# A change to a kernel

A Trainium2 kernel in raw Bass. Each change is traced through the code before it is run; then its result is given, and at the end why.

## The inputs

From the reference program:

~~~python
D_MODEL = 2048
BATCH = 1
SEQ = 512
DEPTH = 1
DEC_BATCH = 8
DEC_SEQ = 1
PAST_LEN = 1024
PAGE_SIZE = 128
MIX_WIDTH = D_MODEL
HEAD_DIM = 128
SB_HEADS = (MIX_WIDTH // 2) // HEAD_DIM
CM_DIM = 128
CM_HEADS = (MIX_WIDTH - SB_HEADS * HEAD_DIM) // CM_DIM
SB_W = SB_HEADS * HEAD_DIM
CM_W = CM_HEADS * CM_DIM
IN_W = 3 * SB_W + 2 * CM_W
CHUNK = 128
Q_BLOCK = 128
D_FF = ((8 * D_MODEL // 3 + 255) // 256) * 256
PLE_DIM = 256
EPS = 1e-6
SB_SCALE = 1.0 / math.sqrt(HEAD_DIM)
SB_BIAS_MIN = 2.0
SB_BIAS_MAX = 8.0
kernel_name = "hymba_stickbreak_chunkmlp_decode_step"
_drawn_inputs = setup_inputs
def setup_inputs(seed: int = 0) -> dict:
    key = jax.random.key(seed)
    ks = jax.random.split(key, 32)
    n_pages = PAST_LEN // PAGE_SIZE
    n_used = DEC_BATCH * n_pages
    n_phys = n_used + max(1, n_used // 4)
    def nrm(k, shape, s):
        return jax.random.normal(k, shape, jnp.float32) * s
    def gain(k, shape):
        return 1.0 + 0.1 * jax.random.normal(k, shape, jnp.float32)
    page_table = jax.random.permutation(ks[4], n_phys)[:n_used].reshape(DEC_BATCH, n_pages).astype(jnp.int32)
    sb_bias = (-jnp.linspace(SB_BIAS_MIN, SB_BIAS_MAX, SB_HEADS, dtype=jnp.float32)[None, :]
               + nrm(ks[25], (DEPTH, SB_HEADS), 0.1))
    return {
        "x_prompt": nrm(ks[0], (BATCH, SEQ, D_MODEL), 1.0),
        "x_sample": nrm(ks[1], (DEC_BATCH, DEC_SEQ, D_MODEL), 1.0),
        "cache_k": nrm(ks[2], (DEPTH, n_phys, PAGE_SIZE, SB_HEADS, HEAD_DIM), 1.0),
        "cache_v": nrm(ks[3], (DEPTH, n_phys, PAGE_SIZE, SB_HEADS, HEAD_DIM), 1.0),
        "page_table": page_table,
        "p_prompt": nrm(ks[5], (DEPTH, BATCH, SEQ, PLE_DIM), 1.0),
        "p_sample": nrm(ks[6], (DEPTH, DEC_BATCH, DEC_SEQ, PLE_DIM), 1.0),
        "g_mix": gain(ks[7], (DEPTH, D_MODEL)),
        "w_in": nrm(ks[8], (DEPTH, D_MODEL, IN_W), D_MODEL ** -0.5),
        "g_q": gain(ks[9], (DEPTH, HEAD_DIM)),
        "g_k": gain(ks[10], (DEPTH, HEAD_DIM)),
        "sb_bias": sb_bias,
        "sgu_ln_g": gain(ks[11], (DEPTH, CM_HEADS, CM_DIM)),
        "sgu_ln_b": nrm(ks[12], (DEPTH, CM_HEADS, CM_DIM), 0.02),
        "w_s": nrm(ks[13], (DEPTH, CM_HEADS, CHUNK, CHUNK), CHUNK ** -0.5),
        "b_s": gain(ks[14], (DEPTH, CM_HEADS, CHUNK)),
        "g_out_sb": gain(ks[15], (DEPTH, SB_W)),
        "g_out_cm": gain(ks[16], (DEPTH, CM_W)),
        "w_out": nrm(ks[17], (DEPTH, MIX_WIDTH, D_MODEL), MIX_WIDTH ** -0.5),
        "g_ffn": gain(ks[18], (DEPTH, D_MODEL)),
        "w_gate": nrm(ks[19], (DEPTH, D_MODEL, D_FF), D_MODEL ** -0.5),
        "w_up": nrm(ks[20], (DEPTH, D_MODEL, D_FF), D_MODEL ** -0.5),
        "w_down": nrm(ks[21], (DEPTH, D_FF, D_MODEL), D_FF ** -0.5),
        "g_ple": gain(ks[22], (DEPTH, D_MODEL)),
        "w_ple_gate": nrm(ks[23], (DEPTH, D_MODEL, D_MODEL), D_MODEL ** -0.5),
        "w_ple_proj": nrm(ks[24], (DEPTH, PLE_DIM, D_MODEL), PLE_DIM ** -0.5),
    }
def setup_inputs(seed=0):
    import zlib
    import numpy as np
    out = dict(_drawn_inputs(seed))
    spreads = {}
    factors = {'sgu_ln_b': 2.908, 'g_ple': 4.359}
    for name, (base, spread) in spreads.items():
        noise = np.random.default_rng([zlib.crc32(name.encode()), seed]).standard_normal(out[name].shape)
        drawn = base * np.exp(spread * noise) if base else spread * noise
        out[name] = __import__('jax').numpy.asarray(drawn.astype(out[name].dtype))
    for name, factor in factors.items():
        out[name] = (out[name] * factor).astype(out[name].dtype)
    return out
~~~

## The kernel

This version passes the check below. Parts that the changes do not touch are left out, as marked.

~~~python
from collections import defaultdict, deque, namedtuple
from contextlib import ExitStack
import concourse.bass as bass
from concourse import mybir
F32 = mybir.dt.float32
F32R = mybir.dt.float32r
I32 = mybir.dt.int32
ALU = mybir.AluOpType
ACT = mybir.ActivationFunctionType
AXIS = mybir.AxisListType
P = 128
D_MODEL = 2048
PROMPT = 512
SAMPLES = 8
TOK = PROMPT + SAMPLES
HALF = TOK // 2
HEADS = 8
# ... lines 18 to 26 left out
U_MLP = HEADS
U_KV = U_MLP + 2 * HEADS
U_OUT = U_KV + 2 * HEADS
U_OUT_SB = U_OUT + 8
U_FFN = U_OUT_SB + 8
# ... lines 32 to 34 left out
U_PROJ = U_LAST_DOWN + FFN_GROUP
# ... lines 36 to 156 left out
    def scalar(u, added, slot, early=False):
# ... lines 158 to 164 left out
    scalar(19, 20, 1, early=True)
# ... lines 166 to 172 left out
    scalar(22, 23, 2, early=True)
# ... lines 174 to 179 left out
    for first, total, free in ((25, 2, 0), (29, 0, 2)):
# ... lines 181 to 192 left out
    scalar(34, 35, 1, early=True)
# ... lines 194 to 229 left out
def v_freed(i):
# ... lines 231 to 238 left out
    return page.add + (0.85 if page.add < U_OUT and (page.add % 2 or page.add < U_KV) else 0.5) + (0.08 if late else 0)
DIAG = lambda kb: slice(kb * P, (kb + 1) * P)
OFF = {0: 512, 1: 1024, 2: 896}
CELLS = 1280
# ... lines 243 to 251 left out
def build(nc, w_units, x_t, p_t, cache_k, cache_v, page_table, g_mix, g_out, g_ffn, g_ple, g_q, g_k,
# ... lines 253 to 257 left out
    with ExitStack() as ctx:
        def sb(name, shape, dt=F32, where=ctx):
            return where.enter_context(nc.sbuf_tensor(name, shape, dt))
        def sem(name):
            return ctx.enter_context(nc.semaphore(name))
        def operand(i, where):
            return [sb(f"op_{half}{i}", [P, GROUPS, HALF], F32R, where=where) for half in ("hi", "lo")]
        with ExitStack() as ffn:
            ops = {i: operand(i, ffn) for i in (0, 1, 2, 5)}
        with ExitStack() as projecting:
# ... lines 268 to 272 left out
        with ExitStack() as ffn:
# ... lines 274 to 279 left out
        with ExitStack() as early:
            k_ring = sb("k_ring", [P, RING, HEADS * P], where=early)
            q_rows = sb("q_rows", [P, HEADS * P], where=early)
            dot_s = sb("dot_s", [P, PAGES * HEADS], where=early)
            acc = sb("acc", [P, HEADS * P], where=early)
            v_ring = sb("v_ring", [P, RING, HEADS * P], where=early)
# ... lines 286 to 292 stand in the diff
            keep_s = sb("keep_s", [P, PAGES * HEADS], where=early)
            chunk_v = sb("chunk_v", [P, HEADS, SAMPLES], where=early)
        with ExitStack() as ffn:
            ops |= {i: operand(i, ffn) for i in (3, 4)}
        h = sb("h", [P, KT, TOK])
        H_KEYS, H_PAGES = 6, 12
        with ExitStack() as first:
            x_sq = sb("x_sq", [P, KT, TOK], where=first)
        with ExitStack() as early:
            q = sb("q", [P, HEADS, TOK], where=early)
            o_cm = sb("o_cm", [P, HEADS, TOK], where=early)
        with ExitStack() as building:
            f = sb("f", [P, KT, TOK], where=building)
        with ExitStack() as ffn:
            ops[6] = operand(6, ffn)
            with ExitStack() as downs:
                t13 = [sb(f"t13_{half}", [P, 2, 2, HALF], F32R, where=downs) for half in ("hi", "lo")]
                t24 = [sb(f"t24_{half}", [P, 2, 2, HALF], F32R, where=downs) for half in ("hi", "lo")]
# ... lines 311 to 317 stand in the diff
        gain_ffn = sb("gain_ffn", [P, KT])
        gain_ple = sb("gain_ple", [P, KT])
        table = sb("table", [1, N_PAGES], I32)
        with ExitStack() as mixer:
            sq = sb("sq", [P, TOK], where=mixer)
# ... lines 323 to 329 stand in the diff
            gain_q = sb("gain_q", [P, 1], where=mixer)
            gain_k = sb("gain_k", [P, 1], where=mixer)
            lng = sb("lng", [P, HEADS], where=mixer)
            lnb = sb("lnb", [P, HEADS], where=mixer)
            bias = sb("bias", [P, HEADS], where=mixer)
            w00 = sb("w00", [P, HEADS], where=mixer)
            dot_pad = sb("dot_pad", [P, 1], where=mixer)
            a_s = sb("a_s", [P, 3, PAGES * HEADS], where=mixer)
            y = sb("y", [P, 2, TOK], where=mixer)
            v_tok = sb("v_tok", [P, 4, P], where=mixer)
            with ExitStack() as mlp:
                vg = sb("vg", [P, TOK], where=mlp)
                ug = sb("ug", [P, TOK], where=mlp)
                w_mix = sb("w_mix", [P, HEADS, P], where=mlp)
# ... lines 344 to 350 stand in the diff
            part = sb("part", [P, 4, HALF], where=ffn)
            b2 = [sb(f"b2_{half}", [P, 2, 2, HALF], F32R, where=ffn) for half in ("hi", "lo")]
            b11 = [sb(f"b11_{half}", [P, 2, HALF], F32R, where=ffn) for half in ("hi", "lo")]
        with ExitStack() as late:
# ... lines 355 to 357 left out
            with ExitStack() as proj_in:
# ... lines 359 to 363 left out
        out_ps = ctx.enter_context(nc.psum_tensor("out_ps", [P, 4, 512], F32))
        pair_ps = ctx.enter_context(nc.psum_tensor("pair_ps", [P, 2, 512], F32))
        tok_mix = ctx.enter_context(nc.psum_tensor("tok_mix", [P, 2, 512], F32))
        tok_ps, mix_ps = tok_mix[:, 0, :], tok_mix[:, 1, :]
# ... lines 368 to 412 left out
        DOWN_BANKS = (bank_x, bank_z, bank_v, bank_x, bank_z, bank_y, bank_v)
# ... lines 414 to 417 left out
        pair_flat = pair_ps[:, :, :].rearrange("p a n -> p (a n)")
# ... lines 419 to 472 left out
        tok_read = sem("tok_read")
        mix_read = sem("mix_read")
        pair_read = sem("pair_read")
        r_done = sem("r_done")
# ... lines 477 to 483 stand in the diff
        masked = sem("masked")
        vec_step = sem("vec_step")
        p_lo_done = sem("p_lo_done")
        op_built = sem("op_built")
# ... lines 488 to 519 left out
        later_ready = sem("later_ready")
# ... lines 521 to 523 left out
        for u in range(U_OUT + 2):
            if u - 1 in SUM_END:
                tok_jobs.append(("later", u - 1))
            if U_MLP + 2 <= u <= U_KV and u % 2 == 0 or U_KV + 2 <= u <= U_OUT and u % 2 == 0:
                tok_jobs.append(("turn", u))
            if U_KV + 3 <= u <= U_OUT + 1 and u % 2 == 1:
# ... lines 530 to 535 left out
        def _(sp):
            def load_unit(u):
                if u >= 2:
                    sp.wait_ge(lo_done, 2 * u - 2)
                src = w_units[u] if u < U_FFN else w_units[U_PROJ + u - U_FFN]
                sp.dma_start(w_raw[:, u % 2, :], src).then_inc(w_in[u % 2], 16)
# ... lines 542 to 570 left out
            for dst, src in ((gain_out[:, :], g_out), (gain_ffn[:, :], g_ffn),
# ... lines 572 to 576 left out
                sp.dma_start(dst, src).then_inc(consts_in, 16)
# ... lines 578 to 580 left out
            for u in range(U_FFN):
# ... lines 582 to 591 left out
                if U_KV + 2 <= u <= U_OUT and u % 2 == 0:
# ... lines 593 to 595 left out
                    sp.wait_ge(out_read, U_KV + 2 * i + 2)
# ... lines 597 to 675 left out
        def _(pool):
            steps = [0]
            def chained(ins):
                steps[0] += 1
                ins.then_inc(pool_step, 1)
                pool.wait_ge(pool_step, steps[0])
            pool.memset(ones[:, :], 1.0).then_inc(ones_built, 1)
            pool.wait_ge(ones_built, 1)
# ... lines 684 to 690 stand in the diff
            chained(pool.affine_select(out=ident[:, :], in_=ones[:, :], compare_op=ALU.is_equal,
                                       fill=0.0, base=0, pattern=[[-1, P]], channel_multiplier=1))
            pool.memset(one[:, :], 1.0).then_inc(built, 1)
            pool.wait_ge(consts_in, CONSTS * 16)
            pool.affine_select(out=w_mix[:, :, :], in_=w_mix[:, :, :], compare_op=ALU.is_ge, fill=0.0,
                               base=0, pattern=[[0, HEADS], [1, P]], channel_multiplier=-1)\
                .then_inc(built, 1)
            def load_v(j):
                page = pool.value_load(table[0:1, j:j + 1], min_val=0, max_val=N_PHYS - 1)
                before, slot_of_v = v_before(j), V_PLAN[j].slot
                if before is None:
# ... lines 702 to 714 left out
            def add_squares(x, total, cols, done=pool_step):
                chained(pool.tensor_tensor(pool_sq[:, cols], x, x, ALU.mult))
                ins = pool.tensor_tensor(total[:, cols], total[:, cols], pool_sq[:, cols], ALU.add)
                if done is pool_step:
# ... lines 719 to 722 left out
            jobs = [(U_OUT + 0.45 if v_before(j) is None else v_freed(v_before(j)), "load", j)
                    for j in range(V_SLOTS, N_PAGES)]
            jobs += [(U_MLP + 3.5 + 2 * i, "mlp", i) for i in range(HEADS)]
            jobs += [(U_KV + 3.97 + 2 * i, "attention", i) for i in range(HEADS - 1)]
# ... lines 727 to 732 left out
            for _, kind, i in sorted(jobs):
# ... lines 734 to 738 left out
                else:
                    pool.wait_ge(tok_read, reads_before("av", U_KV + 3 + 2 * i) + 1)
# ... lines 741 to 749 left out
            pool.tensor_tensor(sb_r[:, PROMPT:TOK], sb_r[:, PROMPT:TOK], y[:, 0, 0:n], ALU.add).then_inc(sb_sum_done, 1)
# ... lines 751 to 790 left out
            for row, half in ((1, 1), (0, 1), (1, 0)):
                pool.dma_start(quarter(row, half), sums_of(q_dram), accum_op=ALU.add).then_inc(merged, 16)
# ... lines 793 to 795 left out
        def _(act):
# ... lines 797 to 799 left out
            def chained(ins):
                steps[0] += 1
                ins.then_inc(act_step, 1)
                act.wait_ge(act_step, steps[0])
            def high_w(u, j):
                cols = slice(j * 8 * P, (j + 1) * 8 * P)
                act.activation(w_hi[:, u % 2, cols], w_raw[:, u % 2, cols], ACT.Copy).then_inc(hi_done, 1)
# ... lines 807 to 812 left out
            def split(dst, src, gain):
                act.activation(dst, src, ACT.Copy, scale=gain).then_inc(x_hi_done, 1)
# ... lines 815 to 826 left out
            def square_head(n, src):
                if n:
                    act.wait_ge(norm_done, n)
                act.activation(sq[:, :], src, ACT.Square).then_inc(sq_done, 1)
            def logits(i):
# ... lines 832 to 834 left out
                chained(act.activation(z[:, 0:1024], pair_flat, ACT.Identity, bias=bias[:, i:i + 1],
                                       scale=SCALE))
                act.activation(z[:, 1024:CELLS], mix_ps[:, 0:CELLS - 1024], ACT.Identity,
                               bias=bias[:, i:i + 1], scale=SCALE).then_inc(z_done, 1)
            def take_turned(u):
# ... lines 840 to 845 stand in the diff
            def soften(jobs):
                for l, zz, _ in jobs:
                    chained(act.activation(l, zz, ACT.Abs))
                for l, _, _ in jobs:
# ... lines 850 to 860 left out
            def weigh_pages(u, n=None):
                pages = [j for j, page in enumerate(V_PLAN) if page.by == "scalar" and page.weigh == u]
                for j in pages if n is None else pages[n:n + 1]:
# ... lines 864 to 866 left out
                    for hd in range(HEADS):
                        values = v_slot(j)[:, hd * P:(hd + 1) * P]
                        at = pg * HEADS + hd
                        ins = act.activation(values, values, ACT.Copy, scale=a_s[:, b % 3, at:at + 1])
# ... lines 871 to 879 left out
            def weigh_residual(k):
# ... lines 881 to 884 left out
                act.activation(f[:, k, :], h[:, k, :], ACT.Copy, scale=gain_ffn[:, k:k + 1]).then_inc(f_done, 1)
# ... lines 886 to 912 left out
            for u in range(1, U_FFN):
# ... lines 914 to 934 left out
                elif u <= U_KV:
# ... lines 936 to 947 left out
                    if u == U_KV:
                        load_ln_exp()
                elif u < U_OUT and u % 2 == 1:
                    i = (u - U_KV - 1) // 2
# ... lines 952 to 966 left out
                elif u <= U_OUT:
                    i = (u - U_KV - 2) // 2
# ... lines 969 to 975 left out
                    soften([(soft[:, :], z[:, :], soft_done)] + sample_job(u))
                    if i:
                        act.wait_ge(av_ready, i)
                    else:
# ... lines 980 to 985 stand in the diff
                    act.activation(z[:, :], z[:, :], ACT.Exp).then_inc(a_done, 1)
                else:
                    split_w(u + 1)
                if u == U_OUT + 3:
# ... lines 990 to 995 stand in the diff
                        if k >= 2:
                            weigh_residual(k - 2)
                if u == U_OUT_SB + 2:
                    act.wait_ge(p_in, 16)
                    act.wait_ge(v_out, 16 * HEADS)
                    for k in range(2):
                        act.activation(p_hi[:, k, :], p_raw[:, k, :], ACT.Copy).then_inc(p_hi_done, 1)
# ... lines 1003 to 1013 left out
            def take_proj(n):
# ... lines 1015 to 1017 left out
                act.activation(halves(proj_stage[:, n % STAGES, :]), tile_ps(n), ACT.Copy).then_inc(proj_taken, 1)
            def high_op(i, g, src, built_at):
                act.wait_ge(op_built, built_at + g + 1)
                act.activation(ops[i][0][:, 4 * g:4 * g + 4, :], src, ACT.Copy).then_inc(op_hi_done, 1)
            def after_end(end):
                act.wait_ge(ended, end)
            def high(job, dst, src):
                act.wait_ge(ended, FREED[job])
                act.activation(dst, src, ACT.Copy).then_inc(hi_done, 1)
# ... lines 1027 to 1057 left out
            def copy_part(n, acc):
                act.activation(part[:, n, :], acc, ACT.Copy).then_inc(copied, 1)
            def pair_of_tiles(item, acc, begun=False):
# ... lines 1061 to 1063 left out
                if not begun:
# ... lines 1065 to 1074 left out
                    if building:
                        c = (v - 1) % 2
                        act.wait_ge(act_built, 4 * (v - 1) + 2)
                        act.activation(t13[0][:, :, c, :], halves(yg[:, 0, :]), ACT.Copy).then_inc(act_hi_done, 1)
# ... lines 1079 to 1082 left out
                    if building:
                        act.wait_ge(act_built, 4 * (v - 1) + 4)
                        act.activation(t24[0][:, :, c, :], yg[:, :, 0:HALF], ACT.Copy).then_inc(act_hi_done, 1)
# ... lines 1086 to 1097 left out
                if up:
                    act.wait_ge(up_done, v + 1)
                    c = v % 2
                    if v < BUILT_UPS:
                        act.activation(b11[0][:, c, :], yg[:, 0, 0:HALF], ACT.Copy).then_inc(act_hi_done, 1)
                        act.activation(b2[0][:, :, c, :], halves(yg[:, 1, :]), ACT.Copy).then_inc(act_hi_done, 1)
                    else:
                        act.activation(act_hi[:, 2 * c:2 * c + 2, :], yg[:, :, :], ACT.Copy).then_inc(act_hi_done, 1)
                else:
# ... lines 1107 to 1111 left out
                    act.activation(yg[:, 1, HALF:TOK], part[:, 2, :], ACT.Silu, scale=-1.0).then_inc(silu_done, 1)
            def down_tiles(item):
                for k in range(DOWN_JOBS):
                    u, i = k // UNIT_JOBS, DOWN_ORDER[k % UNIT_JOBS]
                    after_end(item.end + k + 1)
                    if i not in (5, 2):
# ... lines 1118 to 1123 left out
                        act.activation(stage(n), DOWN_BANKS[i], ACT.Copy).then_inc(copies_staged, 1)
# ... lines 1125 to 1220 left out
        def _(dve):
            count = {}
            def chained(ins, done=vec_step):
                count[done.name] = count.get(done.name, 0) + 1
                ins.then_inc(done, 1)
                dve.wait_ge(done, count[done.name])
            def low_w(u, j):
                dve.wait_ge(hi_done, 2 * u + j + 1)
                cols = slice(j * 8 * P, (j + 1) * 8 * P)
                dve.tensor_tensor(w_lo[:, u % 2, cols], w_raw[:, u % 2, cols], w_hi[:, u % 2, cols],
                                  ALU.subtract).then_inc(lo_done, 1)
            n_split = [0]
            def low_x(slot, src, gain):
                n_split[0] += 1
                dve.wait_ge(x_hi_done, n_split[0])
                dve.scalar_tensor_tensor(out=x_lo[:, slot, :], in0=src, scalar=gain, in1=x_hi[:, slot, :],
                                         op0=ALU.mult, op1=ALU.subtract).then_inc(x_lo_done, 1)
# ... lines 1238 to 1265 left out
            def keep_sample(b):
# ... lines 1267 to 1269 left out
                chained(dve.scalar_tensor_tensor(out=z_s[:, :], in0=z_s[:, :], scalar=0.0,
                                                 in1=soft_s[:, :], op0=ALU.min, op1=ALU.subtract))
# ... lines 1272 to 1274 left out
                for pg in range(PAGES - 3, -1, -1):
                    chained(dve.tensor_tensor(page(soft_s, pg), page(soft_s, pg + 1), page(keep_s, pg + 1),
                                              ALU.add), keep_s_done if pg == 0 else vec_step)
            def take_values(u):
                for n, (v_u, b) in enumerate(V_UNITS):
                    if v_u == u:
# ... lines 1281 to 1284 left out
                        else:
                            dve.wait_ge(v_read, n)
                            dve.tensor_tensor(sums, sums, o_s_ps(u, b), ALU.add).then_inc(v_read, 1)
            def weigh_page(j):
# ... lines 1289 to 1293 left out
                chained(dve.tensor_tensor(values, values, weights, ALU.mult), v_weighed)
            def add_page(j):
# ... lines 1296 to 1298 left out
                chained(dve.tensor_tensor(total, total, v_slot(j), ALU.add), v_added)
            def pages_of(u, early=False):
                for j, page in enumerate(V_PLAN):
                    if page.by == "vector" and page.weigh == u and not early:
                        weigh_page(j)
                    if page.add == u and page.early == early and not is_first(j):
                        add_page(j)
            def weigh_sample(b):
                dve.wait_ge(later_s_ready, b + 1)
                count[tok_read.name] = reads_before("later", SUM_END[b])
                chained(dve.tensor_tensor(z_s[:, :], z_s[:, :], tok_ps[:, 0:PAGES * HEADS], ALU.subtract),
                        tok_read)
                chained(dve.tensor_copy(dot_pad[:, :], z_s[:, 0:1]), arg_s_done)
            def diagonal(x):
                return x[:, 0:PROMPT].rearrange("p (c n) -> p c n", c=4)
            causal4 = causal[:, :].unsqueeze(1).to_broadcast([P, 4, P])
            def keep_head(i):
                dve.wait_ge(soft_done, i + 1)
                chained(dve.scalar_tensor_tensor(out=keep[:, :], in0=z[:, :], scalar=0.0, in1=soft[:, :],
# ... lines 1318 to 1328 stand in the diff
                chained(dve.tensor_tensor(z[:, 1024:CELLS], z[:, 1024:CELLS], mix_ps[:, 0:CELLS - 1024],
                                          ALU.subtract), arg_done)
            def mask_weights(i):
                dve.wait_ge(a_done, i + 1)
                chained(dve.tensor_tensor(diagonal(z), diagonal(z), causal4, ALU.mult), masked)
            def out_tile(n, r):
# ... lines 1335 to 1338 left out
                chained(dve.tensor_tensor(h[:, m, :], h[:, m, :], sq[:, :], ALU.add),
                        h_final if n >= KT else vec_step)
            dve.wait_ge(gain_in, 16)
            for k in range(KT):
                low_x(k, h[:, k, :], gain_mix[:, k:k + 1])
                if k == 0:
                    dve.wait_ge(first_hi_done, 1)
                    dve.tensor_tensor(w_lo[:, 0, 0:FIRST_COLS], w_raw[:, 0, 0:FIRST_COLS], w_hi[:, 0, 0:FIRST_COLS],
                                      ALU.subtract).then_inc(first_lo_done, 1)
                if k == 1:
                    dve.wait_ge(hi_done, 1)
                    dve.tensor_tensor(w_lo[:, 0, FIRST_COLS:8 * P], w_raw[:, 0, FIRST_COLS:8 * P],
                                      w_hi[:, 0, FIRST_COLS:8 * P], ALU.subtract).then_inc(lo_done, 1)
# ... lines 1352 to 1355 left out
            for k in range(2, KT, 2):
                dve.wait_ge(sq_done, k + 2)
                chained(dve.tensor_tensor(x_sq[:, 0:2, :], x_sq[:, 0:2, :], x_sq[:, k:k + 2, :], ALU.add))
            chained(dve.tensor_tensor(x_r[:, :], x_sq[:, 0, :], x_sq[:, 1, :], ALU.add), sum_done)
# ... lines 1360 to 1363 left out
            for u in range(1, U_FFN):
# ... lines 1365 to 1369 left out
                def score_next(early=False):
                    if pages and not (early and pages[0] % PAGES in (0, PAGES - 1)):
                        score_page(pages.pop(0))
                take_values(u - 1)
                if u <= U_OUT:
                    if t > U_KV and t % 2 == 1 and t > U_KV + 2:
                        dve.wait_ge(v_out, 16 * ((t - U_KV - 1) // 2))
# ... lines 1377 to 1421 left out
                elif u <= U_OUT and u % 2 == 0:
                    i = (u - U_KV - 2) // 2
# ... lines 1424 to 1443 left out
                if U_KV < u < U_OUT and u % 2 == 1:
                    i = (u - U_KV - 1) // 2
                    if u > U_KV + 1:
                        low_w(u + 1, 0)
                        low_w(u + 1, 1)
                    pages_of(u, early=True)
# ... lines 1450 to 1462 left out
                if u in SB_SPLITS:
                    for k in SB_SPLITS[u]:
                        low_x(k, q[:, k, :], gain_out[:, k:k + 1])
                if u in SUM_END and u <= U_KV:
# ... lines 1467 to 1472 stand in the diff
                    for k in range(2):
                        dve.wait_ge(p_hi_done, k + 1)
# ... lines 1475 to 1480 stand in the diff
            def low(job, src):
                dve.wait_ge(hi_done, JOB0 + job + 1)
                dve.tensor_tensor(slot(w_lo, job), src, slot(w_hi, job), ALU.subtract).then_inc(lo_done, 1)
            def low_blocks(job, src):
                dve.wait_ge(hi_done, JOB0 + job + 1)
                dve.tensor_tensor(as_blocks(slot(w_lo, job)), src, as_blocks(slot(w_hi, job)), ALU.subtract)\
# ... lines 1487 to 1489 left out
            def add_weights(dst, x, w, op=ALU.add):
                dve.tensor_tensor(dst, x, w, op).then_inc(w_summed, 1)
            def low_pair(item, k):
                src = {0: raw(item.loads), 3: raw(item.loads + 3), 4: raw(item.loads + 1),
                       6: raw(item.loads + 2)}
                low(item.jobs + k, src[k] if k in src else w_sum[:, :])
# ... lines 1496 to 1504 left out
            def down_sums(item, u, n):
                h0, total = item.loads + 2 * u, as_blocks(down_sum(u))
                if n == 0:
# ... lines 1508 to 1512 left out
                    add_weights(blocks_of(h0 + 1, 0), blocks_of(h0, 0), blocks_of(h0 + 1, 0), ALU.subtract)
                elif n == 1:
                    after_low(item.jobs + UNIT_JOBS * u + 2)
                    add_weights(total, total, blocks_of(h0, 0), ALU.subtract)
                else:
                    after_low(item.jobs + UNIT_JOBS * u + 4)
                    add_weights(total, blocks_of(h0, 1), total, ALU.subtract)
# ... lines 1520 to 1556 left out
            def join(dst, x, w):
                dve.tensor_tensor(dst, x, w, ALU.add).then_inc(joined, 1)
            def pair_of_tiles(item, after, acc, begun=False):
# ... lines 1560 to 1565 left out
                if building:
                    dve.wait_ge(act_hi_done, his + 1)
                    dve.tensor_tensor(b11[1][:, c, :], y11, b11[0][:, c, :], ALU.subtract).then_inc(act_lo_done, 1)
                    dve.wait_ge(act_lo_done, lows + 1)
                    dve.tensor_tensor(y11, y12, y11, ALU.subtract).then_inc(act_built, 1)
                    dve.wait_ge(act_built, built + 1)
                    dve.tensor_tensor(y12, y22, y12, ALU.subtract).then_inc(act_built, 1)
# ... lines 1573 to 1575 left out
                if not begun:
                    low_pair(item, 3)
                    last_sum(item)
                    if building:
# ... lines 1580 to 1583 left out
                        dve.tensor_tensor(y11, y22, y11, ALU.subtract).then_inc(act_built, 1)
                        dve.wait_ge(act_built, built + 3)
                        dve.tensor_tensor(y21, y21, y11, ALU.subtract).then_inc(act_built, 1)
# ... lines 1587 to 1608 left out
                if up:
                    dve.wait_ge(ended, item.end + 7)
                    dve.scalar_tensor_tensor(out=y21, in0=x_acc, scalar=-1.0, in1=y21,
                                             op0=ALU.mult, op1=ALU.mult).then_inc(up_read, 1)
                    dve.scalar_tensor_tensor(out=y22, in0=part[:, 2, :], scalar=-1.0, in1=y22,
                                             op0=ALU.mult, op1=ALU.mult).then_inc(up_done, 1)
                begin(after, 3)
                if up and v >= BUILT_UPS:
                    n = v % 2
                    dve.wait_ge(act_hi_done, 4 * BUILT_UPS + v - BUILT_UPS + 1)
                    dve.tensor_tensor(act_lo[:, 2 * n:2 * n + 2, :], yg[:, :, :], act_hi[:, 2 * n:2 * n + 2, :],
                                      ALU.subtract).then_inc(act_lo_done, 1)
            def add_outputs(item, u, n):
# ... lines 1622 to 1624 left out
                dve.tensor_tensor(stage(k), stage(k), (bank_y, bank_v)[n], ALU.add).then_inc(sums_staged, 1)
# ... lines 1626 to 1647 left out
            def scale_op(half_k, half_t, g):
                x = quad(half_k, half_t, g)
                r = h_r[:, half_t * HALF:(half_t + 1) * HALF].unsqueeze(1).to_broadcast([P, 4, HALF])
                dve.tensor_tensor(x, x, r, ALU.mult).then_inc(op_built, 1)
# ... lines 1652 to 1719 left out
            for j in range(2 * FFN_GROUP):
                for k in range(2 * j, 2 * j + 2):
# ... lines 1722 to 1724 left out
                    dve.tensor_tensor(halves(h[:, k, :]), halves(h[:, k, :]), last_ps(k), ALU.add).then_inc(taken, 1)
# ... lines 1726 to 1730 left out
            for m in range(KT - 1):
# ... lines 1732 to 1734 left out
                dve.tensor_tensor(halves(y_gate[:, :]), tile_ps(m), halves(h_r[:, :]), ALU.mult).then_inc(taken, 1)
# ... lines 1736 to 1739 left out
            for a in range(2):
                half = slice(a * HALF, (a + 1) * HALF)
                dve.wait_ge(ended, GATE.end + KT + a)
                dve.tensor_tensor(y_gate[:, half], tile_ps(KT - 1)[:, a, :], h_r[:, half], ALU.mult).then_inc(taken, 1)
# ... lines 1744 to 1747 left out
        def _(pe):
            def block_products(u, blk, t, hi, lo, first, last):
                cols = slice(blk * P, (blk + 1) * P)
                terms = ((w_hi, hi), (w_hi, lo), (w_lo, hi))
                for n, (w, x) in enumerate(terms):
                    for a in range(2):
                        mm = pe.matmul(out_ps[:, 2 * (t % 2) + a, 0:HALF], w[:, u % 2, cols],
                                       x[:, a * HALF:(a + 1) * HALF],
                                       start=first and n == 0, stop=last and n == len(terms) - 1)
                if last:
                    mm.then_inc(out_done, 1)
# ... lines 1759 to 1780 left out
            def sum_features(x, ready, done, reader):
                pe.wait_ge(ready, done)
                wait_free(pair_free, reader)
                for a in range(2):
                    mm = pe.matmul(pair_ps[:, a, 0:HALF], ones[:, :], x[:, a * HALF:(a + 1) * HALF],
                                   start=True, stop=True)
                return mm
            def sum_head(n):
                sum_features(sq, sq_done, X_SQUARES + n + 1, (ln_done, n + 1)).then_inc(ms_ready, 1)
            def turn(src, u, ready, done):
                pe.wait_ge(ready, done)
                pe.wait_ge(tok_read, reads_before("turn", u))
                for c in range(4):
                    mm = pe.transpose(tok_ps[:, c * P:(c + 1) * P], src[:, c * P:(c + 1) * P], ident[:, :])
                mm.then_inc(turned, 1)
            def mix(i):
# ... lines 1797 to 1799 left out
                for c in range(4):
                    mm = pe.matmul(mix_ps[:, c * P:(c + 1) * P], v_tok[:, c, :], w_mix[:, i, :],
                                   start=True, stop=True)
                mm.then_inc(mixed, 1)
            def scores(i):
# ... lines 1805 to 1807 left out
                for kb in range(4):
                    key = k_head[:, kb * P:(kb + 1) * P]
                    mm = pe.matmul(pair_flat[:, DIAG(kb)], key, q[:, i, kb * P:(kb + 1) * P],
                                   start=True, stop=True)
                for kb in range(3):
                    n = (3 - kb) * P
                    key = k_head[:, kb * P:(kb + 1) * P]
                    dst = mix_ps[:, 0:n] if kb == 1 else pair_flat[:, OFF[kb]:OFF[kb] + n]
# ... lines 1816 to 1837 stand in the diff
                for kb in range(4):
                    pe.matmul(tok_ps[:, DIAG(kb)], v_tok[:, kb, :], z[:, DIAG(kb)], start=kb == 0,
                              stop=False, skip_group_check=True)
                for kb in range(3):
                    n = (3 - kb) * P
                    mm = pe.matmul(tok_ps[:, PROMPT - n:PROMPT], v_tok[:, kb, :], z[:, OFF[kb]:OFF[kb] + n],
                                   start=False, stop=kb == 2, skip_group_check=True)
                mm.then_inc(av_ready, 1)
# ... lines 1846 to 1849 left out
            def weigh_values(j, u):
# ... lines 1851 to 1857 left out
                for hd in range(HEADS):
                    at = pg * HEADS + hd
                    mm = pe.matmul(o_s_ps(u, b)[:, hd:hd + 1], v_slot(j)[:, hd * P:(hd + 1) * P],
                                   a_s[:, b % 3, at:at + 1], start=False, stop=j == pages[-1],
                                   skip_group_check=True)
                mm.then_inc(v_used, 1)
            def sum_total(u, b):
# ... lines 1865 to 1867 left out
                for hd in range(HEADS):
                    mm = pe.matmul(o_s_ps(u, b)[:, hd:hd + 1], v_slot(first)[:, hd * P:(hd + 1) * P], ones[:, 0:1],
                                   start=False, stop=True, skip_group_check=True)
                mm.then_inc(total_used, 1)
            def sum_later_sample(b, u):
                pe.wait_ge(keep_s_done, b + 1)
                pe.wait_ge(tok_read, reads_before("later", u))
                n = (PAGES - 1) * HEADS
                pe.matmul(tok_ps[:, 0:PAGES * HEADS], later[:, :], keep_s[:, :], start=True, stop=False,
                          skip_group_check=True)
                pe.matmul(tok_ps[:, 0:n], ones[:, :], soft_s[:, 0:n], start=False, stop=True,
                          skip_group_check=True).then_inc(later_s_ready, 1)
# ... lines 1880 to 1883 left out
            for u in range(1, U_FFN):
# ... lines 1885 to 1928 left out
                elif u == U_MLP:
                    pe.wait_ge(norm_done, HEADS)
                    wait_free(pair_free, (pair_read, 1))
                    for hd in range(HEADS):
                        mm = pe.transpose(pair_flat[0:SAMPLES, hd * P:(hd + 1) * P], q[:, hd, PROMPT:TOK],
                                          ident[:, :])
                    mm.then_inc(q_rows_ready, 1)
# ... lines 1936 to 1945 left out
            def plain_block(job, b, tile, hi, lo, first, last):
                cols = slice(b * P, (b + 1) * P)
                w_h, w_l = slot(w_hi, job)[:, cols], slot(w_lo, job)[:, cols]
                for n, (w, x) in enumerate(((w_h, hi), (w_h, lo), (w_l, hi))):
                    for a in range(2):
                        mm = pe.matmul(tile[:, a, :], w, x[:, a * HALF:(a + 1) * HALF],
                                       start=first and n == 0, stop=last and n == 2)
                if last:
                    mm.then_inc(ended, 1)
            def product(item, k, acc, fresh):
# ... lines 1956 to 1958 left out
                for g in range(GROUPS):
# ... lines 1960 to 1963 left out
                    for n, (w, x) in enumerate(((w_h, hi), (w_h, lo), (w_l, hi))):
                        mm = pe.matmul(acc, w, x[:, g, :], start=fresh and g == 0 and n == 0,
                                       stop=g == GROUPS - 1 and n == 2, skip_group_check=True)
                mm.then_inc(ended, 1)
# ... lines 1968 to 1997 left out
            def down_tiles(item):
                pair0 = 4 * (item.n + 1)
                pe.wait_ge(act_lo_done, lows_of_up(2 * (item.n + 1)))
                for k in range(DOWN_JOBS):
# ... lines 2002 to 2025 left out
                    for a in range(2):
                        for c in range(2):
# ... lines 2028 to 2030 left out
                            for n, (w, x) in enumerate(((w_h, hi), (w_h, lo), (w_l, hi))):
                                mm = pe.matmul(DOWN_BANKS[i][:, a, :], w, x, start=fresh and c == 0 and n == 0,
                                               stop=c == 1 and n == 2, skip_group_check=True)
                    mm.then_inc(ended, 1)
            def sum_residual():
# ... lines 2036 to 2041 left out
                for a in range(2):
                    mm = pe.matmul(pair_ps[:, a, 0:HALF], ones[:, :], f[:, KT - 1, a * HALF:(a + 1) * HALF],
                                   start=False, stop=True)
                mm.then_inc(x_sum_ready, 1)
# ... lines 2046 to 2103 left out
            for a in range(2):
                for b in range(SLOTS):
# ... lines 2106 to 2110 left out
                    for n, (w, x) in enumerate(((w_h, x_hi), (w_h, x_lo), (w_l, x_hi))):
                        mm = pe.matmul(tile_ps(KT - 1)[:, a, :], w, x[:, k, half], start=b == 0 and n == 0,
                                       stop=b == SLOTS - 1 and n == 2)
                mm.then_inc(ended, 1)
# ... lines 2115 to 2183 left out
~~~

## The check

Each version is built for the chip and then run in the instruction-level simulator with its race detector on. The run must end, and the outputs must be finite and agree with the reference within bounds. A version can fail by a data race, a semaphore race, a deadlock, NaN or inf, wrong values, a read of memory that it has not written, or a refusal by the build. The simulator fills memory that was never written with NaN and refuses most reads of bytes that still belong to an earlier tile.

## Change 1, to the kernel above

~~~diff
--- before.py
+++ after.py
@@ -286,7 +286,9 @@
             sb("pad", [P, 32], where=early)
             with ExitStack() as before_keep:
                 k_third = sb("k_third", [P, HEADS * P], where=before_keep)
-            keep = sb("keep", [P, CELLS], where=early)
+            with ExitStack() as plain_keep:
+                keep = sb("keep", [P, CELLS], where=plain_keep)
+            keep_lo = sb("keep_lo", [P, CELLS], F32R, where=early)
             pool_sq = sb("pool_sq", [P, TOK], where=early)
             z_s = sb("z_s", [P, PAGES * HEADS], where=early)
             soft_s = sb("soft_s", [P, PAGES * HEADS], where=early)
@@ -311,7 +313,8 @@
             act_hi = sb("act_hi", [P, FFN_GROUP, TOK], F32R, where=ffn)
             act_lo = sb("act_lo", [P, FFN_GROUP, TOK], F32R, where=ffn)
         proj = sb("proj", [P, KT, TOK])
-        ones = sb("ones", [P, P])
+        ones_r = sb("ones_r", [P, P], F32R)
+        ones = ones_r[:, :].bitcast(F32)
         eps = sb("eps", [P, 1])
         one = sb("one", [P, 1])
         gain_out = sb("gain_out", [P, KT])
@@ -323,7 +326,8 @@
             sb_r = sb("sb_r", [P, TOK], where=mixer)
             cm_r = sb("cm_r", [P, TOK], where=mixer)
             x_r = sb("x_r", [P, TOK], where=mixer)
-            later = sb("later", [P, P], where=mixer)
+            later_r = sb("later_r", [P, P], F32R, where=mixer)
+            later = later_r[:, :].bitcast(F32)
             causal = sb("causal", [P, P], where=mixer)
             ident = sb("ident", [P, P], where=mixer)
             gain_mix = sb("gain_mix", [P, KT], where=mixer)
@@ -344,7 +348,9 @@
                 b_mix = sb("b_mix", [P, HEADS, P], where=mlp)
             k_head = sb("k_head", [P, TOK], where=mixer)
             z = sb("z", [P, CELLS], where=mixer)
-            soft = sb("soft", [P, CELLS], where=mixer)
+            with ExitStack() as softening:
+                soft = sb("soft", [P, CELLS], where=softening)
+            keep_hi = sb("keep_hi", [P, CELLS], F32R, where=mixer)
         with ExitStack() as ffn:
             staging = sb("staging", [P, STAGES, TOK], where=ffn)
             yg = sb("yg", [P, 2, TOK], where=ffn)
@@ -477,7 +483,9 @@
         cm_done = sem("cm_done")
         k_used = sem("k_used")
         z_s_done = sem("z_s_done")
-        keep_done = sem("keep_done")
+        keep_masked = sem("keep_masked")
+        keep_hi_done = sem("keep_hi_done")
+        keep_lo_done = sem("keep_lo_done")
         keep_s_done = sem("keep_s_done")
         arg_done = sem("arg_done")
         arg_s_done = sem("arg_s_done")
@@ -684,7 +692,7 @@
             chained(pool.memset(eps[:, :], EPS))
             chained(pool.memset(cm_r[:, :], 0.0))
             chained(pool.memset(sb_r[:, :], 0.0))
-            chained(pool.affine_select(out=later[:, :], in_=ones[:, :], compare_op=ALU.is_gt, fill=0.0,
+            chained(pool.affine_select(out=later_r[:, :], in_=ones[:, :], compare_op=ALU.is_gt, fill=0.0,
                                        base=0, pattern=[[-1, P]], channel_multiplier=1))
             chained(pool.affine_select(out=causal[:, :], in_=ones[:, :], compare_op=ALU.is_gt, fill=0.0,
                                        base=0, pattern=[[1, P]], channel_multiplier=-1))
@@ -840,6 +848,9 @@
                 act.wait_ge(turned, turns.index(u) + 1)
                 act.activation(v_tok[:, :, :].rearrange("p c n -> p (c n)"), tok_ps[:, :], ACT.Copy)\
                     .then_inc(tok_read, 1)
+            def high_keep(i):
+                act.wait_ge(keep_masked, i + 1)
+                act.activation(keep_hi[:, :], keep[:, :], ACT.Copy).then_inc(keep_hi_done, 1)
             def take_attention(i):
                 act.wait_ge(av_ready, i + 1)
                 act.activation(q[:, i, 0:PROMPT], tok_ps[:, :], ACT.Copy).then_inc(tok_read, 1)
@@ -980,6 +991,8 @@
                         act.wait_ge(mixed, HEADS)
                     take_turned(u)
                     weigh_pages(u)
+                    if u < U_OUT:
+                        high_keep(i)
                 elif u == U_OUT + 2:
                     split_w(u + 1)
                     act.wait_ge(arg_done, HEADS)
@@ -990,6 +1003,8 @@
                     take_attention(HEADS - 1)
                 if u > U_OUT:
                     weigh_pages(u)
+                if u == U_OUT + 1:
+                    high_keep(HEADS - 1)
                 if u > U_OUT_SB:
                     for k in range(2 * (u - U_OUT_SB - 1), 2 * (u - U_OUT_SB)):
                         square_residual(k)
@@ -1318,11 +1333,10 @@
                                                  op0=ALU.max, op1=ALU.add))
                 chained(dve.scalar_tensor_tensor(out=z[:, :], in0=z[:, :], scalar=0.0, in1=soft[:, :],
                                                  op0=ALU.min, op1=ALU.subtract))
-                chained(dve.tensor_tensor(diagonal(keep), diagonal(keep), causal4, ALU.mult))
-                chained(dve.tensor_tensor(soft[:, 0:P], keep[:, DIAG(3)], keep[:, 896:1024], ALU.add))
-                chained(dve.tensor_tensor(soft[:, P:2 * P], keep[:, DIAG(2)], keep[:, 1024:1152], ALU.add))
-                chained(dve.tensor_tensor(soft[:, 2 * P:3 * P], soft[:, 0:P], keep[:, 1152:1280], ALU.add),
-                        keep_done)
+                chained(dve.tensor_tensor(diagonal(keep), diagonal(keep), causal4, ALU.mult), keep_masked)
+            def low_keep(i):
+                dve.wait_ge(keep_hi_done, i + 1)
+                chained(dve.tensor_tensor(keep_lo[:, :], keep[:, :], keep_hi[:, :], ALU.subtract), keep_lo_done)
             def exponents(i):
                 dve.wait_ge(later_ready, i + 1)
                 chained(dve.tensor_tensor(z[:, 0:1024], z[:, 0:1024], pair_flat, ALU.subtract), pair_read)
@@ -1467,6 +1481,8 @@
                     keep_sample(SUM_END.index(u))
                 while pages:
                     score_next()
+                if U_KV < u < U_OUT and u % 2 == 0:
+                    low_keep((u - U_KV - 2) // 2)
                 if u % 2 or u <= U_KV or u >= U_OUT:
                     pages_of(u)
                 if u == U_OUT_SB + 2:
@@ -1475,6 +1491,8 @@
                         dve.tensor_tensor(p_lo[:, k, :], p_raw[:, k, :], p_hi[:, k, :], ALU.subtract)\
                             .then_inc(p_lo_done, 1)
                 if u >= U_OUT:
+                    if u == U_OUT + 1:
+                        low_keep(HEADS - 1)
                     out_tile(2 * (u - U_OUT), cm_r if u < U_OUT_SB else sb_r)
             low_w(U_FFN + 1, 0)
             out_tile(2 * KT - 1, sb_r)
@@ -1816,22 +1834,33 @@
                     mm = pe.matmul(dst, key, q[:, i, PROMPT - n:PROMPT], start=True, stop=True)
                 mm.then_inc(z_ready, 1)
             def sum_later(i):
-                pe.wait_ge(keep_done, i + 1)
                 wait_free(pair_free, (pair_read, i + 2))
                 wait_free(mix_free, (arg_done, i + 1))
-                pe.matmul(pair_flat[:, 0:512], later[:, :], keep[:, 0:512], start=True, stop=True)
-                pe.matmul(pair_flat[:, 512:1024], later[:, :], keep[:, 512:1024], start=True, stop=False,
-                          skip_group_check=True)
-                for col, src in ((512, keep[:, DIAG(1)]), (640, soft[:, P:2 * P]),
-                                 (768, soft[:, 2 * P:3 * P]), (896, keep[:, DIAG(3)])):
-                    pe.matmul(pair_flat[:, col:col + P], ones[:, :], src, start=False, stop=col == 896,
+                for part in (keep_hi, keep_lo):
+                    first, last = part is keep_hi, part is keep_lo
+                    if first:
+                        pe.wait_ge(keep_hi_done, i + 1)
+                    else:
+                        pe.wait_ge(keep_lo_done, i + 1)
+                    pe.matmul(pair_flat[:, 0:512], later_r[:, :], part[:, 0:512], start=first, stop=last,
                               skip_group_check=True)
-                pe.matmul(mix_ps[:, 0:256], later[:, :], keep[:, 1024:CELLS], start=True, stop=False,
-                          skip_group_check=True)
-                pe.matmul(mix_ps[:, 0:P], ones[:, :], keep[:, DIAG(2)], start=False, stop=False,
-                          skip_group_check=True)
-                pe.matmul(mix_ps[:, P:2 * P], ones[:, :], soft[:, 0:P], start=False, stop=True,
-                          skip_group_check=True).then_inc(later_ready, 1)
+                    pe.matmul(pair_flat[:, 512:1024], later_r[:, :], part[:, 512:1024], start=first, stop=False,
+                              skip_group_check=True)
+                    pe.matmul(mix_ps[:, 0:256], later_r[:, :], part[:, 1024:CELLS], start=first, stop=False,
+                              skip_group_check=True)
+                    pe.matmul(pair_flat[:, 512:896], ones_r[:, :], part[:, 128:512], start=False, stop=False,
+                              skip_group_check=True)
+                    pe.matmul(pair_flat[:, 896:1024], ones_r[:, :], part[:, DIAG(3)], start=False, stop=False,
+                              skip_group_check=True)
+                    pe.matmul(pair_flat[:, 640:896], ones_r[:, :], part[:, 1024:CELLS], start=False, stop=False,
+                              skip_group_check=True)
+                    pe.matmul(pair_flat[:, 768:896], ones_r[:, :], part[:, 896:1024], start=False, stop=last,
+                              skip_group_check=True)
+                    pe.matmul(mix_ps[:, 0:256], ones_r[:, :], part[:, 256:512], start=False, stop=False,
+                              skip_group_check=True)
+                    mm = pe.matmul(mix_ps[:, P:2 * P], ones_r[:, :], part[:, 896:1024], start=False, stop=last,
+                                   skip_group_check=True)
+                mm.then_inc(later_ready, 1)
             def attend(i, u):
                 pe.wait_ge(masked, i + 1)
                 pe.wait_ge(tok_read, reads_before("av", u))
~~~

### Trace

1. The hunks in order.
- `keep` moves into `plain_keep`, which closes at once. `keep_lo` (F32R, `[P, CELLS]`) follows it.
- `ones` and `later` become F32 bitcasts of `ones_r` and `later_r`.
- `soft` moves into `softening`, and `keep_hi` (F32R) follows it.
- Semaphore `keep_done` goes. `keep_masked`, `keep_hi_done` and `keep_lo_done` come.
- Pool's `affine_select` writes `later_r`.
- ACT gains `high_keep`, called at even attention units below `U_OUT` and at `U_OUT + 1`.
- DVE loses three sums into `soft` and gains `low_keep`.
- PE's `sum_later` is rewritten over `pair_flat` (two banks) and `mix_ps` (one bank).

2. SBUF layout. Closing `plain_keep` frees 1280 * 4 = 5120 bytes, and `keep_lo` takes 5120 bytes at the same place. The later names `pool_sq`, `z_s` and `soft_s` keep their addresses. `keep_hi` lies over `soft` in the same way. `ones_r` and `later_r` have the old sizes, so there is no growth. `k_third` already shared the start of `keep`, and the first writer of `keep` itself is still `keep_head`.

3. Does `keep_hi` destroy `soft` while it is needed? For head 0, `keep_head(0)` waits `soft_done >= 1`. Two chained `scalar_tensor_tensor` instructions then read `soft`, and the chained mask increments `keep_masked` to 1. ACT waits `keep_masked >= 1` before writing `keep_hi`. Each DVE read of `soft` had its completion waited for before the mask was issued. The three removed sums were the only later printed readers of `soft`. That write is ordered.

4. Does `keep_lo` overwrite `keep` too soon? `low_keep(0)` waits `keep_hi_done >= 1`, so ACT has finished reading `keep`. The subtract has equal input and output addresses and one element order. It is a `tensor_tensor`, which the Trainium skill's VectorE page excludes from the 2-port modes that split an operand into halves. Its output is F32R from an F32 and an F32R input, the form used for `w_lo`. Head 7 counts the same way: `keep_masked` 8, `keep_hi_done` 8, `keep_lo_done` 8.

5. Next-head reuse. `soften` for head 1 writes `soft`, over the `keep_hi` that PE read for head 0. Can it start early? It reads `z`, rewritten by `logits(1)`, while head 0 still needs `z` through `exponents(0)`, the Exp, `mask_weights(0)` and `attend(0)`. `exponents(0)` waits `later_ready >= 1`, set by the last matmul of `sum_later(0)`. The Trainium skill's TensorE page states that matmuls complete in program order, so every read of both parts is over by then. The line in `logits` that waits for `z` is left out, but the old kernel needed the same release, since PE read `soft` then as well. On DVE, `keep_head(1)` waits `soft_done >= 2`, behind the same chain.

6. Are the sums the same? In bank 512:1024 the old additions beyond `later` were:
- 512: D1.
- 640: D2 + keep[1024:1152].
- 768: D3 + keep[896:1024] + keep[1152:1280].
- 896: D3.
The new ones are `part[:, 128:512]` onto 512:896 (D1, D2, D3), D3 onto 896, `part[:, 1024:1280]` onto 640:896, and `part[:, 896:1024]` onto 768:896. All four columns agree. For `mix_ps`, the old was D2 at 0 and D3 + keep[896:1024] at 128. The new adds `part[:, 256:512]` onto 0:256 and `part[:, 896:1024]` onto 128:256. These agree too.

7. Accumulation flags. In the `keep_hi` pass each of the three banks gets one `start=True`, covering 0:512, 512:1024 and `mix_ps[:, 0:256]` before any addition there. In the `keep_lo` pass `start` is False throughout, so it adds to columns already written. Only one group is open per bank. The stop on a part of the bank's columns matches the old shape, with `skip_group_check=True`. Each output stays in one 2 KiB bank: 640:896 lies inside 512:1024.

8. Bank guards. The two `wait_free` calls remain before the first start. DVE reads only after `later_ready`, incremented once, by the final `mm`. No PE write lies outside those two waits.

9. Can PE, ACT and DVE wait on each other? In head 0's unit, `U_KV + 2`, ACT does `soften`, `take_turned`, `weigh_pages`, then `high_keep(0)`. DVE does its scoring, then `low_keep(0)`. PE needs `turn` issued before `sum_later(0)`, because `take_turned` now precedes `high_keep`. The PE loop lines 1885 to 1928 are left out, so that order cannot be confirmed. The last head is shifted: `high_keep(7)` and `low_keep(7)` come at `U_OUT + 1`. ACT's Exp for it comes at `U_OUT + 2` and waits `arg_done >= HEADS`, after both. DVE puts `low_keep(7)` before that unit's `out_tile`. No printed line closes a cycle.

10. Who writes each F32R operand? `keep_hi` is written by ACT as F32R, `keep_lo` by DVE as F32R, and `later_r` by `affine_select(out=later_r[:, :])`. `ones_r` is written by `pool.memset(ones[:, :], 1.0)`, through the F32 view, before every read and behind `ones_built`. Is 1.0 usable as F32R? Its low mantissa bits are zero, so the value is exact under any shortening. Whether the builder demands an F32R writer for an F32R matmul operand, the Trainium skill does not say. The explicit move to `later_r` hints at such a demand, and the memset does not meet it. This stays open as a build risk.

11. Precision. `keep` becomes hi plus rounded lo against exact 0/1 weights, the split already used for weights and activations. The residual error is second order. The F32 uses of `ones` and `later`, such as `sum_later_sample`, read the same 0/1 bytes.

12. Weighing. Values, flags, aliases and counts close. The riskiest new access is `keep_hi` over `soft`, closed by `act.wait_ge(keep_masked, i + 1)` on one side and `later_ready` on the other. The two remaining doubts are a refusal over `ones_r` being filled as F32, met first if it exists, and a hidden PE order that would hang. Neither is shown by a printed line, so the forecast is a pass with a real build risk.

Verdict before the run: it passes the check (chance of passing: 62 in 100).

### Result

The version passed the check. It also gave the right result on a Trainium2 chip.

## Why change 1 passed

A near version read memory that it had not written, or went out of bounds:

~~~text
RuntimeError: Attempt to read data for sbuf tensor later (id: 69) accessed memory that's potentially conflicting with
  - later_r (line 260, 
~~~

From that version to this one:

~~~diff
--- before.py
+++ after.py
@@ -314,7 +314,6 @@
             act_lo = sb("act_lo", [P, FFN_GROUP, TOK], F32R, where=ffn)
         proj = sb("proj", [P, KT, TOK])
-        with ExitStack() as as_f32:
-            ones = sb("ones", [P, P], where=as_f32)
         ones_r = sb("ones_r", [P, P], F32R)
+        ones = ones_r[:, :].bitcast(F32)
         eps = sb("eps", [P, 1])
         one = sb("one", [P, 1])
@@ -328,7 +327,6 @@
             cm_r = sb("cm_r", [P, TOK], where=mixer)
             x_r = sb("x_r", [P, TOK], where=mixer)
-            with ExitStack() as as_f32:
-                later = sb("later", [P, P], where=as_f32)
             later_r = sb("later_r", [P, P], F32R, where=mixer)
+            later = later_r[:, :].bitcast(F32)
             causal = sb("causal", [P, P], where=mixer)
             ident = sb("ident", [P, P], where=mixer)
~~~

The place where this could most easily have broken is the pair of constants that are read under two dtypes. `sum_later` multiplies by `later_r` and `ones_r` as F32R, while `sum_later_sample` still reads `later` and `ones` as F32.

Pool writes the triangle once, with `affine_select(out=later_r[:, :], ...)`. The line `later = later_r[:, :].bitcast(F32)` makes the F32 name a view of that same tensor, so its reads find the bytes under their present owner. `ones = ones_r[:, :].bitcast(F32)` does the same for the memset, which writes through the view.

The near version had `later` as a separate tensor in a closed `as_f32` scope, with `later_r` placed over its bytes. Its message refuses a read of `later` as conflicting with `later_r`. The reading instruction is not printed. The matching `ones` pair stood in the same form, but the message does not name it.

The rule is the check's own: most reads of bytes that belong to another tensor are refused. Equal bytes do not excuse it.

`keep`/`keep_lo` and `soft`/`keep_hi` are also separate tensors on shared bytes. They work because `keep_head` rewrites `keep`, and ACT rewrites `soft`, for each head before the old name is read again.

The trace in hindsight. The forecast was right. Steps 3 to 5 order the overlays, and step 10 traces the constants to their writers. Step 10 did not say that a read of `later` as a separate tensor over the bytes of `later_r` would be refused, which is what the near run shows.

Step 3 is false in "the only later printed readers of `soft`". The removed matmuls in `sum_later` read it too, through `soft[:, P:2 * P]`, `soft[:, 2 * P:3 * P]` and `soft[:, 0:P]`. Step 5 itself notes that PE read it.

The pass settles step 10's build doubt: filling `ones_r` through its F32 view is accepted. It also shows no hang from the PE order that step 9 left open. Step 5 leaned on the left-out wait in `logits`, and step 9 on the left-out PE loop.

To carry over. When a constant written once gets a second dtype name, check that both names are views of one tensor. A second tensor placed over its bytes and written makes reads under the old name refusable, unless that name is written again first.
